# A change to a kernel

A Trainium2 kernel in Tile. Each change is traced through the code before it is run; then its result is given, and at the end why.

## The inputs

From the reference program:

~~~python
D_MODEL = 2048
BATCH = 1
SEQ = 256
DEPTH = 1
P_DIM = 256
EPS = 1e-6
NEG = -1e30
BRANCH_WIDTH = 2048
N_BRANCH = 3
A_INNER = BRANCH_WIDTH
A_HEAD_DIM = 64
A_HEADS = A_INNER // A_HEAD_DIM
A_GROUPS = 8
A_STATE = 128
A_CONV = 4
A_CONV_CH = A_INNER + 2 * A_GROUPS * A_STATE
A_CHUNK = 128
B_HEADS = 16
B_KV_HEADS = 4
B_HEAD_DIM = BRANCH_WIDTH // B_HEADS
B_KV_DIM = B_KV_HEADS * B_HEAD_DIM
CMP_LEN = 32
CMP_STRIDE = 16
CMP_HIDDEN = 256
SEL_LEN = 64
SEL_TOPK = 16
SEL_LOCAL = 2
WINDOW = 512
Q_BLOCK = 128
C_HEADS = 8
C_HEAD_DIM = BRANCH_WIDTH // C_HEADS
C_CHUNK = 128
ROPE_BASE = 10000.0
IN_SIZES = (
    A_INNER, A_INNER, A_GROUPS * A_STATE, A_GROUPS * A_STATE, A_HEADS,
    BRANCH_WIDTH, B_KV_DIM, B_KV_DIM, B_KV_DIM, B_KV_DIM, B_KV_DIM, B_KV_DIM, 3 * B_HEADS, BRANCH_WIDTH,
    BRANCH_WIDTH, BRANCH_WIDTH, BRANCH_WIDTH, BRANCH_WIDTH,
    N_BRANCH * D_MODEL,
)
IN_DIM = sum(IN_SIZES)
kernel_name = 'hybrid_ssd_nsa_retention_block'
~~~

The reference program's inputs, by name, type and shape:

~~~text
x: float32 [1, 256, 2048]
p: float32 [1, 1, 256, 256]
norm_pre: float32 [1, 2048]
norm_post: float32 [1, 2048]
w_in: float32 [1, 2048, 27728]
conv_w: float32 [1, 4, 4096]
conv_b: float32 [1, 4096]
dt_bias: float32 [1, 32]
a_log: float32 [1, 32]
d_skip: float32 [1, 32]
ssm_norm: float32 [1, 2048]
cmp_pe: float32 [1, 2, 32, 128]
cmp_w1: float32 [1, 2, 4096, 256]
cmp_w2: float32 [1, 2, 256, 128]
ret_norm: float32 [1, 2048]
w_branch: float32 [1, 3, 2048, 2048]
w_out: float32 [1, 2048, 2048]
ple_proj: float32 [1, 256, 2048]
ple_gate: float32 [1, 2048, 2048]
ple_norm: float32 [1, 2048]
~~~

## The kernel

This version passes the check below. Parts that the changes do not touch are left out, as marked.

~~~python
from contextlib import ExitStack
import numpy as np
import concourse.bass as bass
import concourse.tile as tile
from concourse import mybir
F32 = mybir.dt.float32
F32R = mybir.dt.float32r
AF = mybir.ActivationFunctionType
ALU = mybir.AluOpType
AX = mybir.AxisListType
P = 128
D = 2048
KT = D // P
T = 256
EPS = 1e-6
NEG = -1e30
CH = 512
OFF = dict(xa=0, za=2048, ba=4096, ca=5120, dta=6144, q=6176, kc=8224, vc=8736, ks=9248, vs=9760,
           kw=10272, vw=10784, gb=11296, zb=11344, qc=13392, kcc=15440, vcc=17488, zc=19536, gm=21584)
def plan():
    s = []
    def add(kind, n):
        s.extend(((kind, n), j) for j in range(4))
    def mix(a, b):
        for j in range(4):
            s.append((a, j))
            s.append((b, j))
    for kind, cnt in (("ba", 2), ("ca", 2), ("xa", 4), ("za", 4)):
        for n in range(cnt):
            add(kind, n)
            if kind == "ba" and n == 0:
                s.append((("sm", 0), 0))
    for n in range(4):
        add("gmA", n)
        add("wA", n)
    add("kc", 0)
    add("vc", 0)
    mix(("ks", 0), ("cmp", 0))
    mix(("vs", 0), ("cmp", 1))
    add("kw", 0)
    add("vw", 0)
    for n in range(4):
        add("q", n)
        add("zb", n)
    for n in range(4):
        add("gmB", n)
        add("wB", n)
    for n in range(4):
        add("qc", n)
        add("kcc", n)
        add("vcc", n)
    for n in range(4):
        add("zc", n)
    for n in range(4):
        add("gmC", n)
    for n in range(4):
        add("wC", n)
    for n in range(4):
        add("wo", n)
    s.append((("pp", 0), 0))
    s.append((("pp", 0), 1))
    for n in range(4):
        add("pg", n)
    return s
POOL = {(("pp", 0), 1), (("pg", 0), 0), (("pg", 0), 1)}
class K:
    pass
DEBUG = False
def build(ctx, tc, I, out, HB=4, WARM=10):
    nc = tc.nc
    ST = plan()
    SM = ST.index((("sm", 0), 0))
    PC = [p for p in ST if p != (("sm", 0), 0)]
    const = ctx.enter_context(tc.tile_pool(name="const", bufs=1))
    big = ctx.enter_context(tc.tile_pool(name="big", bufs=1))
    stream = ctx.enter_context(tc.tile_pool(name="stream", bufs=1))
    work = ctx.enter_context(tc.tile_pool(name="work", bufs=1))
    psum = ctx.enter_context(tc.tile_pool(name="psum", bufs=1, space=bass.MemoryType.PSUM))
    ctx.enter_context(tc.manual_schedule())
    _n = [0]
    def nm(x):
        _n[0] += 1
        return f"{x}_{_n[0]}"
    def W(tag, shape, bufs=2, dt=F32):
        return work.tile(shape, dt, name=nm(tag), tag=tag, bufs=bufs)
    def BIG(tag, shape, dt=F32):
        return big.tile(shape, dt, name=nm(tag), tag=tag, bufs=1)
    def PS(tag, shape, bufs):
        return psum.tile(shape, F32, name=nm(tag), tag=tag, bufs=bufs)
    def mmbank():
        return PS("mm", [P, CH], 3)
    def tpbank(shape):
        return PS("tp", shape, 2)
    def bgbank(shape):
        return PS("bg", shape, 3)
    mm = nc.tensor.matmul
    def mm1(o, lhsT, rhs):
        mm(o, lhsT, rhs, start=True, stop=True)
    def cp(o, i, **kw):
        nc.scalar.activation(o, i, AF.Copy, **kw)
    def tt(o, a_, b_, op, eng=None):
        (eng or nc.vector).tensor_tensor(out=o, in0=a_, in1=b_, op=op)
    def bcm(ap, n):
        return ap.unsqueeze(1).to_broadcast([ap.shape[0], n, ap.shape[1]])
    def bcl(ap, n):
        return ap.unsqueeze(2).to_broadcast([ap.shape[0], ap.shape[1], n])
    cst = const.tile([P, I["cst"].shape[1]], F32, name="cst")
    vec = const.tile([P, I["vec"].shape[1]], F32, name="vec")
    npre = const.tile([P, KT], F32, name="npre")
    nc.scalar.dma_start(npre, I["npre"])
    def views(t_, table):
        r = K()
        o = 0
        for n, shp in table:
            w = int(np.prod(shp))
            ap = t_[:, o:o + w]
            if len(shp) == 2:
                ap = ap.rearrange("p (a b) -> p a b", a=shp[0])
            setattr(r, n, ap)
            o += w
        return r
    CP = views(cst, CST)
    V = views(vec, VEC)
    ident = CP.ident
    mhalf = const.tile([P, 1], F32, name="mhalf")
    nc.vector.memset(mhalf, -0.5)
    ones = const.tile([P, 1], F32, name="ones")
    nc.vector.memset(ones, 1.0)
    def rsqrt(dst, src, n):
        w = src.shape[-1]
        t = W("rs", [P, w], 2)
        nc.vector.tensor_scalar(t, src, 1.0 / n, EPS, ALU.mult, ALU.add)
        tt(dst, t, mhalf.to_broadcast([P, w]), ALU.pow, nc.gpsimd)
    def tr(dst, src, k=P):
        nc.tensor.transpose(dst, src, ident[0:k, 0:k])
    raw, hi_, lo_ = {}, {}, {}
    NH = 2 * len(PC)
    def load(s):
        raw[s] = stream.tile([P, 4 * CH], F32, name=nm("raw"), tag="raw", bufs=3)
        if s >= 4:
            nc.sync.dma_start(raw[s], I["wst"][s])
            return
        step = 1 if s == 0 else 2
        for k in range(0, 4, step):
            kk = slice(4 * s + k, 4 * s + k + step)
            nc.sync.dma_start(xtr[:, kk, :], I["xT"][:, kk, :])
            nc.sync.dma_start(raw[s][:, k * CH:(k + step) * CH], I["wst"][s][:, k * CH:(k + step) * CH])
    def split_hi(h):
        hi_[h] = stream.tile([P, 2 * CH], F32R, name=nm("hi"), tag="hi", bufs=HB)
        cp(hi_[h], raw[h // 2][:, (h % 2) * 2 * CH:(h % 2 + 1) * 2 * CH])
    def split_lo(h):
        lo_[h] = stream.tile([P, 2 * CH], F32R, name=nm("lo"), tag="lo", bufs=HB)
        tt(lo_[h], raw[h // 2][:, (h % 2) * 2 * CH:(h % 2 + 1) * 2 * CH], hi_[h].bitcast(F32), ALU.subtract,
           nc.gpsimd if PC[h // 2] in POOL and h % 2 else None)
    xh = BIG("xh", [P, KT, T], F32R)
    xl = BIG("xl", [P, KT, T], F32R)
    xtr = BIG("yh", [P, KT, T])
    xsq = BIG("yl", [P, KT, T])
    ssq = BIG("y", [P, 2, T])
    wz = W("u1", [P, CH], 2, mybir.dt.bfloat16)
    nc.vector.memset(wz, 0.0)
    wps = bgbank([P, CH])
    for i in range(WARM):
        mm(wps, wz[:, 0:P], wz, start=True, stop=True)
    def first_split(h):
        hi_[h] = stream.tile([P, 2 * CH], F32R, name=nm("hi"), tag="hi", bufs=HB)
        lo_[h] = stream.tile([P, 2 * CH], F32R, name=nm("lo"), tag="lo", bufs=HB)
        for k in range(2):
            kk = 2 * h + k
            cp(xh[:, kk, :], xtr[:, kk, :], scale=npre[:, kk:kk + 1])
            nc.vector.scalar_tensor_tensor(xl[:, kk, :], xtr[:, kk, :], npre[:, kk:kk + 1], xh[:, kk, :].bitcast(F32),
                                           ALU.mult, ALU.subtract)
            r = raw[h // 2][:, ((h % 2) * 2 + k) * CH:((h % 2) * 2 + k + 1) * CH]
            sl = slice(k * CH, (k + 1) * CH)
            cp(hi_[h][:, sl], r)
            tt(lo_[h][:, sl], r, hi_[h][:, sl].bitcast(F32), ALU.subtract)
    rstd = const.tile([P, 2], F32, name="rstd")
    rsc = const.tile([P, 2], F32, name="rsc")
    qsc = const.tile([P, 2, 8], F32, name="qsc")
    ksc = const.tile([P, 2, 8], F32, name="ksc")
    strir = const.tile([P, P], F32R, name="strir")
    rk = [rstd[:, t:t + 1] for t in range(2)]
    def square(h):
        nc.scalar.activation(xsq[:, 2 * h:2 * h + 2, :], xtr[:, 2 * h:2 * h + 2, :], AF.Square)
        if h:
            tt(ssq, xsq[:, 0:2, :] if h == 1 else ssq, xsq[:, 2 * h:2 * h + 2, :], ALU.add, nc.gpsimd)
    def g_stats():
        ps = bgbank([P, 2])
        for t in range(2):
            for i in range(2):
                mm(ps[:, t:t + 1], ssq[:, i, t * P:(t + 1) * P], ones, start=i == 0, stop=i == 1)
        yield
        rsqrt(rstd, ps, D)
        nc.vector.tensor_scalar_mul(rsc, rstd, 128.0 ** -0.5)
        for t in range(2):
            nc.vector.tensor_scalar_mul(qsc[:, t, :], CP.xi[:, t, :], rk[t])
            nc.vector.tensor_scalar_mul(ksc[:, t, :], CP.gneg[:, t, :], rk[t])
        cp(strir, CP.stri)
    sg = const.tile([P, 2, 48], F32, name="sg")
    dt = const.tile([P, 2, 32], F32, name="dt")
    a = const.tile([P, 2, 32], F32, name="a")
    ahl = const.tile([P, 2, 2, 32], F32R, name="ahl")
    dend = const.tile([P, 32], F32, name="dend")
    eacs = const.tile([P, 32], F32, name="eacs")
    S = K()
    S.ev = {}
    done = set()
    def sm_load():
        S.wsr = stream.tile([P, KT, 80], F32, name="wsr", tag="raw", bufs=3)
        nc.sync.dma_start(S.wsr, I["ws"])
    def sm_split():
        S.ws = BIG("mg", [P, 2, KT, 80], F32R)
        cp(S.ws[:, 0], S.wsr)
        tt(S.ws[:, 1], S.wsr, S.ws[:, 0].bitcast(F32), ALU.subtract)
    def sm_mm():
        S.smp = mmbank()
        for k in range(KT):
            for i, (x_, w_) in enumerate(((xh, 0), (xh, 1), (xl, 0))):
                mm(S.smp[0:80, 0:T], S.ws[:, w_, k, :], x_[:, k, :], start=(k == 0 and i == 0),
                   stop=(k == KT - 1 and i == 2))
    def g_small():
        yield
        sT = W("u1", [80, T], 2)
        cp(sT, S.smp[0:80, 0:T])
        yield
        pst = tpbank([P, 2, 80])
        for t in range(2):
            tr(pst[:, t, :], sT[:, t * P:(t + 1) * P], 80)
        yield
        v = W("dtv", [P, 2, 32], 1)
        for t in range(2):
            nc.vector.scalar_tensor_tensor(v[:, t, :], pst[:, t, 0:32], rk[t], V.dtb, ALU.mult, ALU.add)
            nc.scalar.activation(sg[:, t, :], pst[:, t, 32:80], AF.Sigmoid, scale=rk[t])
        e = W("dte", [P, 2, 32], 1)
        nc.vector.scalar_tensor_tensor(e, v, -1.0, v, ALU.mult, ALU.min)
        nc.scalar.activation(e, e, AF.Exp)
        ea = W("dta", [P, 32], 1)
        nc.scalar.activation(ea, V.alog, AF.Exp)
        z = W("dtz", [P, 2, 32], 1)
        nc.vector.tensor_scalar_add(z, e, 2.0)
        nc.vector.reciprocal(z, z)
        nc.vector.tensor_mul(z, z, e)
        w2 = W("dtw", [P, 2, 32], 1)
        nc.vector.tensor_mul(w2, z, z)
        pl = W("dtp", [P, 2, 32], 1)
        nc.vector.tensor_scalar_mul(pl, w2, 1.0 / 17.0)
        for c in (15, 13, 11, 9, 7, 5, 3):
            nc.vector.scalar_tensor_tensor(pl, pl, 1.0 / c, w2, ALU.add, ALU.mult)
        nc.vector.scalar_tensor_tensor(pl, pl, 1.0, z, ALU.add, ALU.mult)
        nc.vector.tensor_scalar_max(v, v, 0.0)
        nc.vector.scalar_tensor_tensor(dt, pl, 2.0, v, ALU.mult, ALU.add)
        for t in range(2):
            nc.vector.scalar_tensor_tensor(a[:, t, :], ea, -1.0, dt[:, t, :], ALU.mult, ALU.mult)
        cp(ahl[:, 0], a)
        tt(ahl[:, 1], a, ahl[:, 0].bitcast(F32), ALU.subtract)
        for _ in range(5):
            yield
        ps = bgbank([P, 2, 32])
        mm1(ps[:, 0, :], CP.stri, a[:, 0, :])
        mm1(ps[:, 1, :], CP.tri, a[:, 1, :])
        yield
        nc.scalar.activation(dend, ps[:, 0, :], AF.Exp)
        nc.scalar.activation(eacs, ps[:, 1, :], AF.Exp)
    def evac_raw(ps, scale):
        r = W("ev", [P, CH], 4)
        cp(r, ps, scale=scale)
        return r
    def to_T(rows, pair):
        tp = tpbank([P, 2, T])
        for jj in range(2):
            for t in range(2):
                c0 = (2 * pair + jj) * P
                tr(tp[:, jj, t * P:(t + 1) * P], rows[t][:, c0:c0 + P])
        return tp
    def evs(kind, n):
        return [S.ev[kind, n, t] for t in range(2)]
    def conv_ct(cv, tp, ct, jj):
        nc.scalar.activation(cv[:, jj, :], tp[:, jj, :], AF.Identity, scale=V.cw[:, ct, 3:4], bias=V.cb[:, ct:ct + 1])
        for j in (2, 1, 0):
            sh = 3 - j
            nc.vector.scalar_tensor_tensor(cv[:, jj, sh:], tp[:, jj, :T - sh], V.cw[:, ct, j:j + 1], cv[:, jj, sh:],
                                           ALU.mult, ALU.add)
    def g_ba(n):
        if n == 0:
            S.BC = BIG("yl", [P, 16, T])
            S.misc = BIG("mg", [P, 2, D])
            S.y = BIG("y", [P, 2, D])
            S.Bn = S.misc[:, 1, 0:1024].rearrange("p (g n) -> p g n", g=8)
        rows = evs("ba", n)
        yield from conv4(rows, 16 + 4 * n, S.BC[:, 4 * n:4 * n + 4, :])
        tp = tpbank([P, 4, P])
        for g in range(4):
            tr(tp[:, g, :], S.BC[:, 4 * n + g, 0:P])
        yield
        cp(S.Bn[:, 4 * n:4 * n + 4, :], tp)
    def conv4(rows, ct0, dest):
        for pr in range(2):
            tp = to_T(rows, pr)
            yield
            cv = W("u1", [P, 2, T], 2)
            for jj in range(2):
                conv_ct(cv, tp, ct0 + 2 * pr + jj, jj)
            if pr == 1:
                yield
                yield
            nc.scalar.activation(dest[:, 2 * pr:2 * pr + 2, :], cv, AF.Silu)
            yield
        yield
        yield
    def g_ca(n):
        rows = evs("ca", n)
        yield from conv4(rows, 24 + 4 * n, S.BC[:, 8 + 4 * n:12 + 4 * n, :])
        S.CB = S.misc[:, 0, :].rearrange("p (c g l) -> p c g l", c=2, g=8)
        for c in range(2):
            csl = slice(c * P, (c + 1) * P)
            ps = bgbank([P, 4, P])
            for g in range(4):
                mm1(ps[:, g, :], S.BC[:, 4 * n + g, csl], S.BC[:, 8 + 4 * n + g, csl])
            yield
            tt(S.CB[:, c, 4 * n:4 * n + 4, :], ps, bcm(CP.tri, 4), ALU.mult)
            if c == 0:
                yield
    def g_xa(n):
        rows = evs("xa", n)
        hsl = slice(8 * n, 8 * n + 8)
        ysl = slice(n * CH, (n + 1) * CH)
        yv = [S.y[:, c, ysl] for c in range(2)]
        yvh = [v.rearrange("p (h d) -> p h d", h=8) for v in yv]
        xs = [W("u2", [P, 2, T], 2) for _ in range(2)]
        asg = {}
        Ms = {}
        def prep(c, gi):
            if gi == 0:
                asg[c, gi] = [W("u4", [P, 4, P], 2, F32R) for _ in range(2)]
            else:
                g_ = W("gate", [P, 2, 4, P], 1, F32R)
                asg[c, gi] = [g_[:, 0], g_[:, 1]]
            g4 = 4 * (2 * n + gi)
            for i in range(2):
                tt(asg[c, gi][i], bcl(ahl[:, i, c, g4:g4 + 4].bitcast(F32), P), bcm(CP.tri, 4), ALU.mult, nc.gpsimd)
        def seg(c, gi):
            p_ = bgbank([P, 4, P])
            for i in range(2):
                mm(p_, strir, asg[c, gi][i], start=i == 0, stop=i == 1)
            return p_
        def decay(c, gi, p_):
            M = Ms[c, gi] = W("u5", [P, 4, P], 2)
            nc.scalar.activation(M, p_, AF.Exp)
            tt(M, M, bcm(S.CB[:, c, 2 * n + gi, :], 4), ALU.mult)
        def ydiag(c):
            yd = bgbank([P, CH])
            for gi in range(2):
                for h in range(4):
                    hh = gi * 4 + h
                    mm1(yd[:, hh * 64:(hh + 1) * 64], Ms[c, gi][:, h, :], xdt[c][:, hh, :])
            return yd
        def back(c):
            tp = tpbank([P, CH])
            for j in range(4):
                tr(tp[:, j * P:(j + 1) * P], xs[j // 2][:, j % 2, c * P:(c + 1) * P])
            return tp.rearrange("p (h d) -> p h d", h=8)
        def back_post(c, tph):
            xd = W("u3", [P, 8, 64], 4)
            tt(xd, tph, bcl(dt[:, c, hsl], 64), ALU.mult)
            tt(yvh[c], tph, bcl(V.dsk[:, hsl], 64), ALU.mult)
            return xd
        for pr in range(2):
            tp = to_T(rows, pr)
            yield
            if pr == 1:
                nc.scalar.activation(xs[0], cv, AF.Silu)
            cv = W("u1", [P, 2, T], 2)
# ... lines 373 to 416 left out
        tt(yv[1], yv[1], tmp.rearrange("p h d -> p (h d)"), ALU.add, nc.gpsimd)
        done.add(("xa", n))
    def ev_z(ps, kind, n, t):
        assert (("xa", n) if kind == "za" else ("vcc", n)) in done
        sz = W("ev", [P, CH], 4)
        nc.scalar.activation(sz, ps, AF.Silu, scale=rk[t])
        ysl = S.y[:, t, n * CH:(n + 1) * CH]
        tt(ysl, ysl, sz, ALU.mult)
    def put_T(tp, hi, lo, ct, gain):
        if gain is None:
            cp(hi[:, ct:ct + 2, :], tp)
            tt(lo[:, ct:ct + 2, :], tp, hi[:, ct:ct + 2, :].bitcast(F32), ALU.subtract)
            return
        for jj in range(2):
            c = ct + jj
            cp(hi[:, c, :], tp[:, jj, :], scale=gain[:, c:c + 1])
            nc.vector.scalar_tensor_tensor(lo[:, c, :], tp[:, jj, :], gain[:, c:c + 1], hi[:, c, :].bitcast(F32),
                                           ALU.mult, ALU.subtract)
    def y_tiles():
        S.yh = BIG("yh", [P, KT, T], F32R)
        S.yl = BIG("yl", [P, KT, T], F32R)
    def g_z(kind, n, gain):
        if n == 0:
# ... lines 440 to 442 left out
        for pr in range(2):
            tp = to_T([S.y[:, t, n * CH:(n + 1) * CH] for t in range(2)], pr)
            yield
            put_T(tp, S.yh, S.yl, 4 * n + 2 * pr, gain)
            if kind == "za":
                jk = W("u6", [P, CH], 2)
# ... lines 449 to 451 left out
        if kind == "za" and n == 3:
            s2 = W("s2", [P, 2], 1)
            nc.vector.tensor_reduce(s2, S.ssA, AX.X, ALU.add)
            S.rA = const.tile([P, 2], F32, name="rA")
            rsqrt(S.rA, s2, D)
    def g_k(kind):
        rows = evs(kind, 0)
        if kind == "ks":
            S.k2 = BIG("yh", [P, 2, 4, 2, T], F32R)
        b = 0 if kind == "ks" else 1
        for pr in range(2):
            tp = to_T(rows, pr)
# ... lines 464 to 469 left out
    def g_cmpin(i):
        rows = evs("kc" if i == 0 else "vc", 0)
        kcT = W("gate", [P, 4, T], 1)
        for pr in range(2):
# ... lines 474 to 477 left out
        if i == 0:
            S.blk = [BIG("yl", [P, 32, 120], F32R), None]
            S.w2 = W("u2", [P, 2, 2, P], 2)
            nc.sync.dma_start(S.w2, I["w2"])
            S.sid = W("u2", [P, P], 2)
            nc.sync.dma_start(S.sid, I["sid"])
        else:
            S.blk[1] = BIG("y", [P, 32, 120], F32R)
        bl = S.blk[i]
        prev = None
        for l0 in (0, 8, 16, 24, None):
            yield
            cur = None
            if l0 is not None:
                bf = W("u1", [P, 8, 4, 15], 2)
                m, lo = divmod(l0, 16)
                src = kcT.rearrange("p g (j l) -> p g l j", l=16)[:, :, lo:lo + 8, m:m + 15]
                for g in range(4):
                    tt(bf[:, :, g, :], src[:, g], bcl(V.pe[:, i, l0:l0 + 8], 15), ALU.add, nc.gpsimd)
# ... lines 497 to 502 left out
            yield
        done.add(("cmpin", i))
    def cmp_mm(i, j, h):
        assert ("cmpin", i) in done
        if j == 0 and h == 0:
            S.cacc = bgbank([P, CH])
        H = 2 * PC.index((("cmp", i), j)) + h
        for l4 in range(4):
            l = 8 * j + 4 * h + l4
            for q, w_ in enumerate((hi_[H], lo_[H])):
                mm(S.cacc[0:120, 0:256], S.blk[i][:, l, :], w_[:, l4 * 256:(l4 + 1) * 256],
                   start=(l == 0 and q == 0), stop=(l == 31 and q == 1))
    def g_cmpout(i):
        ps = S.cacc
# ... lines 517 to 544 left out
        S.vc2 = W("vc2", [48, 4, P], 1, F32R)
        cp(S.vc2, op[0:48])
        tt(S.vc2[32:48], op[32:48], S.vc2[32:48].bitcast(F32), ALU.subtract)
    def g_q(g):
# ... lines 549 to 552 left out
        if g == 0:
            S.y = BIG("y", [P, 16, T])
        prs = {}
        pcs = {}
        sgs = [sg[:, t, :].rearrange("p (h b) -> p h b", b=3) for t in range(2)]
        def q_post(pr, tp):
            sl = slice(2 * pr, 2 * pr + 2)
            cp(qh[:, sl, :], tp)
            nc.vector.tensor_copy(qT[pr], tp)
            tt(ql[pr], tp, qh[:, sl, :].bitcast(F32), ALU.subtract)
        def cmp_scores(t):
            sc = bgbank([P, 4, 16])
            for r in range(4):
                mm1(sc[:, r, :], qT[r // 2][:, r % 2, t * P:(t + 1) * P], S.kc2[:, g * 32:g * 32 + 16])
            return sc
        def cmp_soft1(t, sc):
            ss = W("ss", [P, 4, 16], 2)
            tt(ss, sc, bcm(CP.cadd[:, t, :], 4), ALU.add)
            mx = W("mx", [P, 4], 2)
            nc.vector.tensor_reduce(mx, ss, AX.X, ALU.max)
            tt(ss, ss, bcl(mx, 16), ALU.subtract)
            nc.scalar.activation(ss, ss, AF.Exp)
            return ss
        def cmp_soft2(t, ss):
            sm = W("sm", [P, 4], 2)
            nc.vector.tensor_reduce(sm, ss, AX.X, ALU.add)
            nc.vector.reciprocal(sm, sm)
            tt(sm, sm, sgs[t][:, 4 * g:4 * g + 4, 0], ALU.mult)
            tt(ss, ss, bcm(CP.cmul[:, t, :], 4), ALU.mult)
            pc = W("pc", [P, 4, 48], 1)
            tt(pc[:, :, 0:16], ss, bcl(sm, 16), ALU.mult)
            pch = W("pch", [P, 4, 16], 1, F32R)
            cp(pch, pc[:, :, 0:16])
# ... lines 586 to 589 left out
        def cmp_T(pc):
            tpc = tpbank([48, 4, P])
            for r in range(4):
                tr(tpc[:, r, :], pc[:, r, :])
            return tpc
        def cmp_Tpost(t, tpc):
            pcs[t] = W("u5", [48, 4, P], 2, F32R)
            cp(pcs[t], tpc)
        def scores(t, r):
            nk = (t + 1) * P
            s2 = bgbank([P, 2, nk])
            q1, q2 = qh[:, r, t * P:(t + 1) * P], ql[r // 2][:, r % 2, t * P:(t + 1) * P]
            for i, (q_, j) in enumerate(((q1, 0), (q1, 1), (q2, 0))):
                mm(s2, q_, S.k2[:, j, g, :, 0:nk], start=i == 0, stop=i == 2)
            return s2
# ... lines 605 to 617 left out
        def soft2(t, r):
            pr_, sm2 = prs[t, r]
            nc.vector.reciprocal(sm2, sm2)
            tt(sm2, sm2, sgs[t][:, 4 * g + r, 1:3], ALU.mult)
            for b in range(2):
                nc.vector.tensor_scalar_mul(pr_[:, b, :], pr_[:, b, :], sm2[:, b:b + 1])
        def pT(t, b, kt):
            tp = tpbank([P, 4, P])
            for r in range(4):
                tr(tp[:, r, :], prs[t, r][0][:, b, kt * P:(kt + 1) * P])
            return tp
        def pT_post(tp):
            ph = W("u1", [P, 4, P], 2, F32R)
            pl = W("u2", [P, 4, P], 2, F32R)
            cp(ph, tp)
            tt(pl, tp, ph.bitcast(F32), ALU.subtract)
            return ph, pl
        def o_mm(ob, b, kt, p2, start):
            for i, (a_, b_) in enumerate(((0, 0), (0, 1), (1, 0))):
                mm(ob, S.v2[:, a_, b, kt, g * P:(g + 1) * P], p2[b_], start=start and i == 0, stop=False)
        def o_end(t, ob):
            mm(ob, S.vc2[:, g, :], pcs[t], start=False, stop=True)
        def o_evac(t, ob):
            cp(S.y[:, 4 * g:4 * g + 4, t * P:(t + 1) * P], ob)
# ... lines 642 to 723 left out
    def g_zb(n):
# ... lines 725 to 733 left out
        y_tiles()
        for c in range(0, KT, 2):
            cp(S.yh[:, c:c + 2, :], S.y[:, c:c + 2, :])
            tt(S.yl[:, c:c + 2, :], S.y[:, c:c + 2, :], S.yh[:, c:c + 2, :].bitcast(F32), ALU.subtract)
            if c == 6:
                yield
                yield
    def ev_rot(ps, kind, n, t):
        tab = qsc if kind == "qc" else ksc
        rot = W("u3", [P, 2, 2, P], 4)
        t1 = W("u1", [P, 2, 2, P], 2)
# ... lines 745 to 753 left out
    def g_vcc(n):
        if n == 0:
            S.y = BIG("y", [P, 2, D])
        for h in range(2):
            hd = 2 * n + h
# ... lines 759 to 768 left out
            for c in range(2):
                for d in range(2):
                    mm(sp[:, 0:2, :] if c == 0 else sp[:, 2, :], kT[:, d, c * P:(c + 1) * P], qT[:, d, c * P:],
                       start=d == 0, stop=d == 1)
            yield
# ... lines 774 to 795 left out
            if h == 0:
                yield
        done.add(("vcc", n))
    def ev_w(ps, br, n, t):
        sl = slice(n * CH, (n + 1) * CH)
        g = S.gate[n][:, t, :]
        if br == "A":
            if n == 0 and t == 0:
                S.mg = BIG("mg", [P, 2, D])
            nc.vector.scalar_tensor_tensor(S.mg[:, t, sl], ps, S.rA[:, t:t + 1], g, ALU.mult, ALU.mult)
        else:
            tmp = W("u6", [P, CH], 2)
            tt(tmp, ps, g, ALU.mult)
            tt(S.mg[:, t, sl], S.mg[:, t, sl], tmp, ALU.add, nc.gpsimd)
    def ev_gm(ps, br, n, t):
        if t == 0:
            if n == 0:
                S.gate = {}
            if br == "C":
                if n == 0:
                    S.gC = BIG("y", [P, 2, D])
                S.gate[n] = S.gC[:, :, n * CH:(n + 1) * CH]
            else:
                S.gate[n] = W("gate", [P, 2, CH], 1)
        nc.scalar.activation(S.gate[n][:, t, :], ps, AF.Sigmoid, scale=rk[t])
    def g_wC(n):
        if n == 0:
            S.mh = BIG("xh", [P, KT, T], F32R)
            S.ml = BIG("xl", [P, KT, T], F32R)
        yield
        yield
        for pr in range(2):
            tp = to_T([S.mg[:, t, n * CH:(n + 1) * CH] for t in range(2)], pr)
            yield
            put_T(tp, S.mh, S.ml, 4 * n + 2 * pr, None)
            if pr == 0:
                yield
        done.add(("mT", n))
    def wo_begin():
        S.x1 = BIG("mg", [P, 2, D])
        S.xr = BIG("y", [P, 2, D])
        for t in range(2):
            nc.sync.dma_start(S.xr[:, t, :], I["xn"][t])
        S.gn = []
# ... lines 840 to 842 left out
        S.pT = W("u1", [P, 2, T], 2)
        nc.sync.dma_start(S.pT, I["pT"])
        S.ph = W("u4", [P, 2, T], 2, F32R)
        S.pl = W("u4", [P, 2, T], 2, F32R)
# ... lines 847 to 850 left out
    def p_split():
        cp(S.ph, S.pT)
        tt(S.pl, S.pT, S.ph.bitcast(F32), ALU.subtract)
    def ev_wo(ps, n, t):
# ... lines 855 to 857 left out
        tt(S.x1[:, t, sl], ps, S.gn[n], ALU.mult)
        if n == 1 and t == 0:
            p_split()
        if n == 3:
# ... lines 862 to 866 left out
    def tot(ss, t, dst):
        s = W("tot", [P, 1], 2)
        nc.vector.tensor_reduce(s, ss[:, t, :], AX.X, ALU.add)
        rsqrt(dst[:, t:t + 1], s, D)
    def x1_sum(t, n):
        sl = slice(n * CH, (n + 1) * CH)
        nc.vector.scalar_tensor_tensor(S.x1[:, t, sl], S.x1[:, t, sl], S.r1[:, t:t + 1], S.xr[:, t, sl],
                                       ALU.mult, ALU.add)
    def x1_T(t, n):
        tp = tpbank([P, 4, P])
        for j in range(4):
            tr(tp[:, j, :], S.x1[:, t, n * CH + j * P:n * CH + (j + 1) * P])
        return tp
    def x1_put(t, n, tp):
        hv = S.x1h[:, 4 * n:4 * n + 4, t * P:(t + 1) * P]
        cp(hv, tp)
        tt(S.x1l[:, 4 * n:4 * n + 4, t * P:(t + 1) * P], tp, hv.bitcast(F32), ALU.subtract)
    def x1_sq(t):
        for n in range(4):
            jk = W("u6", [P, CH], 2)
            nc.scalar.activation(jk, S.x1[:, t, n * CH:(n + 1) * CH], AF.Square, accum_out=S.ss2[:, t, n:n + 1])
        tot(S.ss2, t, S.r2)
    def g_fin():
        S.x1h = BIG("yh", [P, KT, T], F32R)
        S.x1l = BIG("yl", [P, KT, T], F32R)
        for _ in range(6):
            yield
# ... lines 894 to 900 left out
            if t == 0:
                yield
                yield
        yield
        x1_sq(0)
        yield
        yield
        x1_sq(1)
    def pp_begin():
        S.e = BIG("xh", [P, 2, D])
        S.pn = BIG("xl", [P, D])
        nc.sync.dma_start(S.pn, I["plen"])
    def ev_pp(ps, u):
        n, t = divmod(u, 2)
        cp(S.e[:, t, n * CH:(n + 1) * CH], ps)
    def pp_mm(u):
        n, t = divmod(u, 2)
        H = 2 * PC.index((("pp", 0), 0)) + n
        ps = mmbank()
        tsl = slice(t * P, (t + 1) * P)
        for k in range(2):
            sl = slice(k * CH, (k + 1) * CH)
            for i, (x_, w_) in enumerate(((S.ph, hi_), (S.ph, lo_), (S.pl, hi_))):
                mm(ps, x_[:, k, tsl], w_[H][:, sl], start=(k == 0 and i == 0), stop=(k == 1 and i == 2))
        return ps
    def ev_pg(ps, n, t):
        sl = slice(n * CH, (n + 1) * CH)
        g = W("ev", [P, CH], 4)
        nc.scalar.activation(g, ps, AF.Sigmoid, scale=S.r2[:, t:t + 1])
        tt(g, g, S.e[:, t, sl], ALU.mult)
        jk = W("u6", [P, CH], 2)
        nc.scalar.activation(jk, g, AF.Square, accum_out=S.ss3[:, t, n:n + 1])
        tt(S.e[:, t, sl], g, S.pn[:, sl], ALU.mult)
        if n == 3:
            tot(S.ss3, t, S.r3)
            for m in range(4):
                ms = slice(m * CH, (m + 1) * CH)
                nc.vector.scalar_tensor_tensor(S.e[:, t, ms], S.e[:, t, ms], S.r3[:, t:t + 1], S.x1[:, t, ms],
                                               ALU.mult, ALU.add)
                nc.sync.dma_start(out[t * P:(t + 1) * P, ms], S.e[:, t, ms])
    def evac(ch, ps, t):
        kind, n = ch
        if kind in ("ba", "ca", "xa", "kc", "vc", "ks", "kw", "vcc"):
            S.ev[kind, n, t] = evac_raw(ps, rk[t])
        elif kind == "q":
            S.ev[kind, n, t] = evac_raw(ps, rsc[:, t:t + 1])
        elif kind in ("vs", "vw"):
            if kind == "vs" and t == 0:
                S.v2 = BIG("yl", [P, 2, 2, 2, CH], F32R)
            b = 0 if kind == "vs" else 1
            hi = S.v2[:, 0, b, t, :]
            cp(hi, ps, scale=rk[t])
            nc.vector.scalar_tensor_tensor(S.v2[:, 1, b, t, :], ps, rk[t], hi.bitcast(F32), ALU.mult, ALU.subtract)
        elif kind in ("qc", "kcc"):
            S.ev[kind, n, t] = ev_rot(ps, kind, n, t)
        elif kind == "zb":
            S.ev[kind, n, t] = W("ev", [P, CH], 4)
            nc.scalar.activation(S.ev[kind, n, t], ps, AF.Silu, scale=rk[t])
        elif kind in ("za", "zc"):
            ev_z(ps, kind, n, t)
        elif kind[:2] == "gm":
            ev_gm(ps, kind[2], n, t)
        elif kind in ("wA", "wB", "wC"):
            ev_w(ps, kind[1], n, t)
        elif kind == "wo":
            ev_wo(ps, n, t)
        elif kind == "pg":
            ev_pg(ps, n, t)
    def after(ch):
        kind, n = ch
        f = {"ba": lambda: g_ba(n), "ca": lambda: g_ca(n), "xa": lambda: g_xa(n), "za": lambda: g_z("za", n, V.ssm),
             "kc": lambda: g_cmpin(0), "vc": lambda: g_cmpin(1), "ks": lambda: g_k("ks"), "kw": lambda: g_k("kw"),
             "q": lambda: g_q(n), "zb": lambda: g_zb(n), "vcc": lambda: g_vcc(n),
             "zc": lambda: g_z("zc", n, V.ret), "wC": lambda: g_wC(n)}.get(kind)
        if f:
            queue.append(f())
    def lhs(kind):
        if kind in ("wA", "wB", "wC"):
            return S.yh, S.yl
        if kind == "wo":
            return S.mh, S.ml
        if kind == "pg":
            return S.x1h, S.x1l
        return xh, xl
    queue = []
    def step(g):
        try:
            next(g)
            return True
        except StopIteration:
            queue.remove(g)
            return False
    def drain():
        if queue and DEBUG:
            print("drained", [q_.__name__ for q_ in queue])
        while queue:
            step(queue[0])
    acc = {}
    slots = []
    i = 0
    while i < len(ST):
        ch, j = ST[i]
        if ch[0] == "sm":
            slots.append(("sm",))
            i += 1
        elif ch[0] == "cmp":
            for h in range(2):
                slots.append(("cmp", ch[1], j, h))
            i += 1
        elif ch[0] == "pp":
            slots.extend(("pp", 4 * j + u) for u in range(4))
            i += 1
        elif ch in (("wo", 3), ("pg", 3)) and j == 2 or ch == ("pg", 0) and j == 0:
            for t in range(2):
                for d in range(2):
                    slots.append(("mm", ch, [(j + d, h, t) for h in range(2)]))
            i += 2
        elif j == 3:
            for t in range(2):
                slots.append(("mm", ch, [(j, h, t) for h in range(2)]))
            i += 1
        else:
            for h in range(2):
                slots.append(("mm", ch, [(j, h, t) for t in range(2)]))
            i += 1
    def halves(sl):
        if sl[0] == "sm":
            return []
        if sl[0] == "cmp":
            return [2 * PC.index((("cmp", sl[1]), sl[2])) + sl[3]]
        if sl[0] == "pp":
            return [2 * PC.index((("pp", 0), 0)) + sl[1] // 2]
        return [2 * PC.index((sl[1], j)) + h for j, h, t in sl[2]]
    uses = [halves(sl) for sl in slots]
    last_use = {}
    for i, u in enumerate(uses):
        for h in u:
            last_use[h] = i
    def products(ch, j, h, t):
        H_, L_ = lhs(ch[0])
        if j == 0 and h == 0:
            acc[ch, t] = mmbank()
        ps = acc[ch, t]
        tsl = slice(t * P, (t + 1) * P)
        hh = 2 * PC.index((ch, j)) + h
        for k in range(2):
            wh, wl = (w[hh][:, k * CH:(k + 1) * CH] for w in (hi_, lo_))
            kk = 4 * j + 2 * h + k
            mm(ps, H_[:, kk, tsl], wh, start=(kk == 0), stop=False)
            mm(ps, H_[:, kk, tsl], wl, start=False, stop=False)
            mm(ps, L_[:, kk, tsl], wh, start=False, stop=(kk == KT - 1))
    nxt = K()
    nxt.load, nxt.hi, nxt.lo = 0, 0, 0
    for s in range(3):
        load(s)
        nxt.load += 1
    def ahead(i, need):
        cur = max([h for u in uses[:i + 1] for h in u], default=-1)
        while nxt.load < len(PC):
            s = nxt.load
            if s == 4 and nxt.lo >= 4 and "sm" not in done:
                sm_load()
                nc.sync.dma_start(cst, I["cst"])
                nc.sync.dma_start(vec, I["vec"])
                done.add("sm")
            if nxt.lo < 2 * (s - 1 if s in (4, 5) else s - 2) or s == 6 and "sm split" not in done:
                break
            load(s)
            nxt.load += 1
        if need is not None:
            top_hi = top_lo = need
        else:
            top_hi, top_lo = cur + 3, cur + 2
        while nxt.hi < NH and nxt.hi <= top_hi and nxt.hi // 2 < nxt.load:
            h = nxt.hi
            if h < 8:
                if h > top_lo:
                    break
                first_split(h)
                nxt.lo = h + 1
            else:
                if need is None and last_use[h - HB] > i:
                    break
                split_hi(h)
            nxt.hi += 1
        while nxt.lo < nxt.hi and nxt.lo <= top_lo:
            split_lo(nxt.lo)
            nxt.lo += 1
    evq = []
    def flush():
        while evq:
            e = evq.pop(0)
            if e[0] == "pp":
                ev_pp(e[1], e[2])
                continue
            ch, t = e
            evac(ch, acc.pop((ch, t)), t)
            if t == 1:
                after(ch)
    for i, sl in enumerate(slots):
        if uses[i]:
            ahead(i - 1, max(uses[i]))
        if sl[0] == "mm" and sl[1] in (("wA", 0), ("wB", 0), ("wC", 0)) and sl[2][0][:2] == (0, 0):
            drain()
        if sl[0] == "mm" and sl[1] == ("wo", 0):
            if sl[2][0][:2] == (0, 0):
                wo_begin()
            if sl[2][0][0] == 3:
                assert ("mT", 3) in done
        st = None
        if i == 7:
            st = g_stats()
            next(st)
        g = None
        while queue and g is None:
            g = queue[0]
            if not step(g):
                g = None
        if sl[0] == "mm":
            for j, h, t in sl[2]:
                products(sl[1], j, h, t)
        elif sl[0] == "cmp":
            cmp_mm(*sl[1:])
        elif sl[0] == "sm":
            sm_mm()
        elif sl[0] == "pp":
            if sl[1] == 0:
                pp_begin()
            pps = pp_mm(sl[1])
        if st:
            next(st, None)
        flush()
        if g:
            step(g)
        if sl[0] == "sm":
            queue.append(g_small())
        if sl[0] == "cmp" and sl[2] == 3 and sl[3] == 1:
            queue.append(g_cmpout(sl[1]))
        if sl[0] == "pp":
            evq.append(("pp", pps, sl[1]))
        if sl[0] == "mm":
            for j, h, t in sl[2]:
                if j == 3 and h == 1:
                    evq.append((sl[1], t))
        ahead(i, None)
        if i < 7:
            square(i)
            if i == 6:
                square(7)
                sm_split()
                done.add("sm split")
    drain()
    flush()
CST = [("ident", (P,)), ("tri", (P,)), ("stri", (P,)), ("cos", (2, P)), ("sin", (2, P)),
       ("causal", (P,)), ("cadd", (2, 16)), ("cmul", (2, 16)), ("xi", (2, 8)), ("gneg", (2, 8))]
VEC = [("ssm", (16,)), ("ret", (16,)), ("cw", (32, 4)), ("cb", (32,)), ("dtb", (32,)), ("alog", (32,)),
       ("dsk", (32,)), ("pe", (2, 32))]
_lg = np.log1p(-np.exp2(-5.0 - np.arange(8)))
def constants():
    i = np.arange(P)
    c = {}
    c["ident"] = np.eye(P)
    c["tri"] = i[:, None] <= i[None, :]
    c["stri"] = i[:, None] > i[None, :]
    inv = np.float32(10000.0) ** (-np.arange(0, 256, 2, dtype=np.float32) / np.float32(256))
    pos = np.arange(T, dtype=np.float32)
    ang = (pos[:, None] * inv[None, :]).astype(np.float32)
    c["cos"] = np.cos(ang).reshape(2, P, P).transpose(1, 0, 2)
    c["sin"] = np.sin(ang).reshape(2, P, P).transpose(1, 0, 2)
    tt = np.arange(T).reshape(2, P).T
    c["causal"] = np.where(i[None, :] <= i[:, None], 0.0, NEG)
    n = np.arange(16)
    ok = (n * 16 + 31)[None, None, :] <= tt[:, :, None]
    c["cadd"] = np.where(ok, 0.0, NEG)
    c["cmul"] = ok
    c["xi"] = np.exp(_lg * (tt[:, :, None] + 1.0))
    c["gneg"] = np.exp(-_lg * (tt[:, :, None] + 1.0)) / 16.0
    return np.ascontiguousarray(
        np.concatenate([np.asarray(c[k], np.float64).reshape(P, -1) for k, _ in CST], 1).astype(np.float32))
def stacked_identity():
    sid = np.zeros((P, P))
    for g in range(4):
        for n in range(15):
            sid[g * 15 + n, g * 32 + n] = sid[60 + g * 15 + n, g * 32 + n] = 1
    return sid.astype(np.float32)
def layout(inputs):
    f = {k: np.asarray(v) for k, v in inputs.items()}
    w_in = f["w_in"][0]
    def cols(x):
        return x.reshape(-1, P).T
    def rep(x):
        return np.broadcast_to(x[None, :], (P, x.shape[0]))
    def block(w):
        return w.reshape(4, 4, P, CH).transpose(0, 2, 1, 3).reshape(4, P, 4 * CH)
    def chunk(kind, n):
        sl = slice(n * CH, (n + 1) * CH)
        if kind[:2] == "gm":
            o = OFF["gm"] + D * "ABC".index(kind[2]) + n * CH
            return w_in[:, o:o + CH]
        if kind in ("wA", "wB", "wC"):
            return f["w_branch"][0, "ABC".index(kind[1])][:, sl]
        if kind == "wo":
            return f["w_out"][0][:, sl]
        if kind == "pg":
            return f["ple_gate"][0][:, sl]
        o = OFF[kind] + n * CH
        w = w_in[:, o:o + CH]
        if kind in ("qc", "kcc"):
            w = w.reshape(D, 2, P, 2).transpose(0, 1, 3, 2).reshape(D, CH)
        return w
    ST = plan()
    ST.remove((("sm", 0), 0))
    wst = np.empty((len(ST), P, 4 * CH), np.float32)
    cache = {}
    for s, (ch, j) in enumerate(ST):
        if ch[0] == "cmp":
            w = f["cmp_w1"][0, ch[1]].reshape(4, 8, P, 256)[j]
            wst[s] = w.transpose(1, 0, 2).reshape(P, 2048)
        elif ch[0] == "pp":
            w = f["ple_proj"][0][:, j * 1024:(j + 1) * 1024].reshape(2, P, 2, CH)
            wst[s] = w.transpose(1, 2, 0, 3).reshape(P, 2048)
        else:
            if ch not in cache:
                cache[ch] = block(chunk(*ch))
            wst[s] = cache[ch][j]
    ws = np.concatenate([w_in[:, OFF["dta"]:OFF["dta"] + 32], w_in[:, OFF["gb"]:OFF["gb"] + 48]], 1)
    v = {"ssm": cols(f["ssm_norm"][0]), "ret": cols(f["ret_norm"][0]),
         "cw": f["conv_w"][0].reshape(4, 32, P).transpose(2, 1, 0), "cb": cols(f["conv_b"][0]),
         "dtb": rep(f["dt_bias"][0]), "alog": rep(f["a_log"][0]), "dsk": rep(f["d_skip"][0]),
         "pe": f["cmp_pe"][0].transpose(2, 0, 1)}
    x = f["x"][0]
    return {
        "wst": wst,
        "ws": np.ascontiguousarray(ws.reshape(KT, P, 80).transpose(1, 0, 2)),
        "xT": np.ascontiguousarray(x.T.reshape(KT, P, T).transpose(1, 0, 2)),
        "xn": np.ascontiguousarray(x.reshape(2, P, D)),
        "pT": np.ascontiguousarray(f["p"][0, 0].T.reshape(2, P, T).transpose(1, 0, 2)),
        "npost": np.ascontiguousarray(rep(f["norm_post"][0])),
        "plen": np.ascontiguousarray(rep(f["ple_norm"][0])),
        "w2": np.ascontiguousarray(f["cmp_w2"][0].reshape(2, 2, P, P).transpose(2, 0, 1, 3)),
        "sid": stacked_identity(),
        "npre": np.ascontiguousarray(cols(f["norm_pre"][0])),
        "vec": np.ascontiguousarray(np.concatenate([v[k].reshape(P, -1) for k, _ in VEC], 1)),
        "cst": constants(),
    }
def kernel(**inputs):
    import concourse.bacc as bacc
    from concourse.bass_utils import run_bass_kernel_spmd
    arrays = layout(inputs)
    nc = bacc.Bacc("TRN2", target_bir_lowering=False, num_devices=1)
    I = {n: nc.dram_tensor(n, a.shape, mybir.dt.from_np(a.dtype), kind="ExternalInput").ap() for n, a in arrays.items()}
    out = nc.dram_tensor("out_0_dram", (T, D), F32, kind="ExternalOutput").ap()
    with tile.TileContext(nc, schedule_with_timeline_sim=True) as tc:
        with ExitStack() as ctx:
            build(ctx, tc, I, out)
    r = run_bass_kernel_spmd(nc, [arrays], core_ids=[0])
    return r.results[0]["out_0_dram"].reshape(1, T, D)
~~~

## The check

Each version is built for the chip and then run in the instruction-level simulator with its race detector on. The run must end, and the outputs must be finite and agree with the reference within bounds. A version can fail by a data race, a semaphore race, a deadlock, NaN or inf, wrong values, a read of memory that it has not written, or a refusal by the build. The simulator fills memory that was never written with NaN and refuses most reads of bytes that still belong to an earlier tile. Tile gives a tile its slot at its first write; tiles of one tag take their slots in the order in which the code first writes them, while other ready work may be reordered; a deadlock over slots is found when the kernel is built.

## Change 1, to the kernel above

~~~diff
--- before.py
+++ after.py
@@ -28,7 +28,7 @@
     for kind, cnt in (("ba", 2), ("ca", 2), ("xa", 4), ("za", 4)):
         for n in range(cnt):
             add(kind, n)
-            if kind == "ba" and n == 0:
+            if kind == "ba" and n == 1:
                 s.append((("sm", 0), 0))
     for n in range(4):
         add("gmA", n)
@@ -209,7 +209,7 @@
         S.wsr = stream.tile([P, KT, 80], F32, name="wsr", tag="raw", bufs=3)
         nc.sync.dma_start(S.wsr, I["ws"])
     def sm_split():
-        S.ws = BIG("mg", [P, 2, KT, 80], F32R)
+        S.ws = BIG("yh", [P, 2, KT, 80], F32R)
         cp(S.ws[:, 0], S.wsr)
         tt(S.ws[:, 1], S.wsr, S.ws[:, 0].bitcast(F32), ALU.subtract)
     def sm_mm():
@@ -1058,13 +1058,14 @@
         cur = max([h for u in uses[:i + 1] for h in u], default=-1)
         while nxt.load < len(PC):
             s = nxt.load
-            if s == 4 and nxt.lo >= 4 and "sm" not in done:
-                sm_load()
+            if s == 4 and "cst" not in done:
                 nc.sync.dma_start(cst, I["cst"])
                 nc.sync.dma_start(vec, I["vec"])
-                done.add("sm")
-            if nxt.lo < 2 * (s - 1 if s in (4, 5) else s - 2) or s == 6 and "sm split" not in done:
+                done.add("cst")
+            if nxt.lo < 2 * (s - 1 if s in (SM - 1, SM) else s - 2) or s == SM + 1 and "sm split" not in done:
                 break
+            if s == SM - 1:
+                sm_load()
             load(s)
             nxt.load += 1
         if need is not None:
@@ -1087,6 +1088,7 @@
             split_lo(nxt.lo)
             nxt.lo += 1
     evq = []
+    SLSM = slots.index(("sm",))
     def flush():
         while evq:
             e = evq.pop(0)
@@ -1130,6 +1132,14 @@
         if st:
             next(st, None)
         flush()
+        if i < 7:
+            square(i)
+        if i == 6:
+            square(7)
+        ahead(i, None)
+        if i == SLSM - 2:
+            sm_split()
+            done.add("sm split")
         if g:
             step(g)
         if sl[0] == "sm":
@@ -1142,13 +1152,6 @@
             for j, h, t in sl[2]:
                 if j == 3 and h == 1:
                     evq.append((sl[1], t))
-        ahead(i, None)
-        if i < 7:
-            square(i)
-            if i == 6:
-                square(7)
-                sm_split()
-                done.add("sm split")
     drain()
     flush()
 CST = [("ident", (P,)), ("tri", (P,)), ("stri", (P,)), ("cos", (2, P)), ("sin", (2, P)),
~~~

### Trace

1. Hunks in order.
 - `plan()`: the small-weight entry follows ba1 instead of ba0, so `SM` goes from 4 to 8.
 - `sm_split`: `S.ws` moves from tag "mg" to tag "yh" (`bufs=1`), shape [P,2,16,80] F32R.
 - `ahead`: the cst/vec DMAs get their own flag "cst". `sm_load()` runs just before `load(7)`. The gates become `s in (SM - 1, SM)` and `s == SM + 1`. Tag "raw" (3 slots) is touched.
 - `SLSM = slots.index(("sm",))` is new.
 - Loop body: `square`, `ahead(i, None)` and `sm_split` move from the end of the trip to just after `flush()`. `sm_split` runs at `SLSM - 2` instead of 6.

2. Slot numbers. A normal chunk gives two slots for each of j=0,1,2 and two for j=3, so eight. ba0 is slots 0-7, ba1 8-15, sm 16, ca0 17-24, ca1 25-32, xa0 33-40. Hence `SLSM` = 16 and `sm_split` runs in trip 14. `layout` removes the sm entry just as `PC` does, so the indices into `wst` still agree.

3. Do the raw slots turn over without a tile waiting for a read that is issued later? First writes go raw0..raw6, wsr, raw7, raw8, raw9, raw10, over three slots.
 - raw3 replaces raw0: gate lo>=2. raw4 replaces raw1: now 2*(4-2)=4. raw5: 6. raw6: 8.
 - wsr replaces raw4, which needs lo>=10; raw7 replaces raw5, which needs lo>=12. Both sit behind the gate for s=7, `2 * (s - 1)` = 12, because `sm_load()` comes after the `break`.
 - raw8 replaces raw6: gate 14. raw9 replaces wsr: gate "sm split". raw10 replaces raw7: gate 16.
 Every gate equals or exceeds the need. `sm_load` runs once, since `nxt.load` passes 7 once.

4. Can the gates starve a trip? Trip 14 needs halves 14 and 15 (piece 7). After `ahead(10, None)`, cur=10 and `top_lo`=12; `last_use[8]`=8 lets half 12 through, so lo reaches 13. `ahead(9, 10)`, at the start of trip 10, already sees lo>=12 and issues wsr and raw7, so both are traced before trip 14. So nothing is asked for that a gate withholds, and `S.wsr` is written before `cp(S.ws[:, 0], S.wsr)`.

5. Is "yh" free for `S.ws`? Its earlier tile is `xtr`, 16 KiB per partition; `S.ws` is 2*16*80*4 = 10240 bytes, so the tag does not grow. Readers of `xtr` are `first_split(0..7)` and `square(0..7)`. The last square is in trip 6, and half 7 is split before trip 6 multiplies. `S.ws` is first written in trip 14. Its reader `sm_mm` is trip 16. The next printed "yh" user is `y_tiles()`; its call in `g_z` is in omitted lines, but za chunks follow ca and xa, far past trip 16.

6. What becomes of "mg"? `g_ba(0)` is queued by the flush of trip 8 and starts in trip 9, now before sm. It takes `S.misc = BIG("mg", ...)`. With `S.ws` still in "mg" that would clash; under "yh" nothing precedes it. `S.BC` takes "yl" from `xsq`, last read by the trip 6 add; `S.y` takes "y" from `ssq`, read by `g_stats` in trip 7. All are earlier.

7. Does moving `square` change what it reads? In trip i it reads xtr columns 2i and 2i+1, loaded by piece i//2. Trip 0 uses piece 0. Piece 3 is issued in trip 1, when `ahead(0, None)` has left lo=3. Trip 6 reads pieces already multiplied. `square(7)` follows `square(6)`, and trip 7 then opens `g_stats`, so `ssq` is complete in program order.

8. cst and vec: the block runs the first time `nxt.load` is 4, in trip 1 just after load(3). First uses are `CP.xi`, `CP.gneg` and `CP.stri` in trip 7 and `ident`, `V.cw` and `V.cb` in trip 9. The writes precede them, and Tile supplies the waits.

9. Does the earlier `ahead(i, None)` break hi/lo reuse? The guard `last_use[h - HB] > i` assumes trip i's matmuls are issued. The call now follows `products`, `cmp_mm`, `sm_mm` or `pp_mm`, so that still holds. In trip 14, half 18 lies in piece 9 and waits; halves 16 and 17 replace 12 and 13, last used in trips 12 and 13. `evq` additions and the second generator step come afterwards, and `ahead` reads neither.

10. PSUM tag "mm", three banks: ba0 takes 0 and 1, ba1 takes 2 and 0 (ba0 t0 is evacuated in trip 7). `smp` at trip 16 takes bank 1, evacuated in trip 8. ca0 at trip 17 takes 2 (evacuated in trip 15) and 0 (trip 16's flush). ca1 at trip 25 wants bank 1, so `smp` must be read by then. Is it?

11. The queue gives two steps per trip from its head. `g_ba` has nine yields, ten steps: `g_ba(0)` fills trips 9-13. `g_ba(1)` is queued in trip 16's flush, ahead of `g_small`, and fills 17-21. `g_small` takes its first step and the `sT` copy of `smp` in trip 22, before trip 25. It finishes in trip 26: `dt`, `sg` and `ahl` are set in trip 23, `eacs` and `dend` in trip 26. `g_ca(0)`, queued in 25, follows in 27-32, and `g_ca(1)` starts in 34. `g_xa(0)` starts no earlier than 42, so `dt` and `ahl` exist.

12. Tag "ev", four slots: ca0 rows (trips 24, 25) replace ba0 rows, read by 13. ca1 rows (32, 33) replace ba1 rows, read by 21. xa0 rows (40, 41) replace ca0 rows, read within 27-32. No tile is overtaken. "tp" allocations lie inside one generator at a time, and so do the "u1" ones of the ba, ca and small-weight steps.

13. Reordered streams: `sm_split` puts one ScalarE copy and one VectorE subtract after trip 14's splits; both wait only on the wsr DMA and on old readers of "yh". Operands are SBUF, fp32 in and F32R out as before. The Trainium skill has the ScalarE and VectorE queues strictly FIFO, so a hang needs a wait on something issued later; steps 3, 5, 9 and 10 found none.

14. Weighing. The riskiest new access is `S.ws` written over `xtr` in "yh", closed by `if i == SLSM - 2:` coming eight trips after the last `square`. The next is wsr's raw slot, closed by `s == SM + 1 and "sm split" not in done`. Arithmetic is unchanged. The omitted lines were not needed for these orders. A pass is expected.

Verdict before the run: it passes the check (chance of passing: 92 in 100).

### Result

The version passed the check.

## Why change 1 passed

A near version deadlocked:

~~~text
DeadlockException: Deadlock detected!
Tile mg_69_523 (needed by I-524, InstActivation from kernel.py::100) is waiting for a slot of tag 'mg' of pool 'big' (bufs=1); all of that tag's slots are held by mg_47_381.
Tile raw_72_530 (needed by I-531, InstDMACopy from kernel.py::141) is waiting for a slot of tag 'raw' of pool 'stream' (bufs=3); all of that tag's slots are held by raw_70_526, raw_71_528, wsr_414.
If the tiles on a line above must be live at the same time, raise bufs= for their tag or give some of them another tag.
  line 1256, in kernel: with tile.TileContext(nc, schedule_with_timeline_sim=True) as tc:
~~~

From that version to this one:

~~~diff
--- before.py
+++ after.py
@@ -210,5 +210,5 @@
         nc.sync.dma_start(S.wsr, I["ws"])
     def sm_split():
-        S.ws = BIG("mg", [P, 2, KT, 80], F32R)
+        S.ws = BIG("yh", [P, 2, KT, 80], F32R)
         cp(S.ws[:, 0], S.wsr)
         tt(S.ws[:, 1], S.wsr, S.ws[:, 0].bitcast(F32), ALU.subtract)
~~~

The weakest place is where `S.ws` lives. With `sm_split` moved to `if i == SLSM - 2:` (trip 14), `g_ba(0)` has already started in trip 9 and run `S.misc = BIG("mg", [P, 2, D])`. Tag "mg" has `bufs=1`; `S.misc` takes the slot at its first write, the `S.Bn` copy of trip 13, and stays live: `g_ba(1)` still writes `S.Bn`, and `decay` still reads `S.CB`, both issued after trip 14.

The line that keeps it right is `S.ws = BIG("yh", [P, 2, KT, 80], F32R)`. The earlier "yh" tile, `xtr`, is last read in trip 6, and `S.ws` is smaller: 10240 against 16384 bytes per partition.

The near version differs only there. Its message has mg_69_523, needed by the activation I-524 (likely `cp(S.ws[:, 0], S.wsr)`), waiting on mg_47_381 (likely `S.misc`). Later ScalarE work that `S.misc` needs, such as the `S.Bn` copy, sits behind I-524 in the written order, which `tc.manual_schedule()` keeps. `wsr_414` cannot be released either, so raw_72_530 also waits.

The original kernel kept "mg" safely: `sm_split` ran in trip 6 and `sm_mm` in slot 8, before `g_ba(0)`.

The deciding rule is that, where `tc.manual_schedule()` keeps each engine's written order, a tile's slot must not depend on work queued behind its own first write. It comes from the code's tag and order, its `tc.manual_schedule()` and the message.

On a chip. No chip run of this version is shown, and a pass in the simulator leaves that open.

The trace in hindsight. The forecast was right. Steps 5 and 6 decided it: step 6 said `S.ws` kept in "mg" "would clash" with `S.misc`, which the near run confirms, and step 5 showed "yh" free from trip 6.

No step that the verdict rests on proved false. Step 13's "both wait only" is too narrow: the subtract also reads `S.ws[:, 0]`, so it waits on the ScalarE copy too, which is issued before it.

Step 3's slot pairing, such as "raw9 replaces wsr", rested on a fixed rotation. The near run lists raw_70 and raw_71 (likely pieces 9 and 10) holding slots beside `wsr_414`, so there freed slots were simply reused. Which slot each took in the passing version is not run.

Step 5 leaned on left-out lines of `g_z` for the next "yh" user. The pass settles the doubts over gates, "mm" banks and "ev" rows: a deadlock over these slots is found when the kernel is built.

To carry over. When a tile's first write moves later in the program, list the tiles of its single-slot tag that are now first written before it, and check that each one's last use is issued ahead of it.
